# Tidying of semaphore waits: norm tiles on two engines, the causal conv loop, and the convolution FFN loop on the Vector engine

A Trainium2 kernel in raw Bass, reviewed for correctness before it was run.

## The reference

~~~python
import jax, jax.numpy as jnp
from jax import lax
import numpy as np
D_MODEL = 1024
BATCH = 1
SEQ = 512
DEPTH = 2
CHUNK = 64
N_EVEN = (DEPTH + 1) // 2
N_ODD = DEPTH // 2
D_MIX = D_MODEL
D_A = D_MIX // 2
A_HEADS = 8
A_HEAD_DIM = D_A // A_HEADS
A_CONV = 4
LRU_C = 8.0
D_B = D_MIX // 2
B_GROUPS = 8
B_GROUP_DIM = D_B // B_GROUPS
SGU_BLOCK = 128
N_HEADS = 16
HEAD_DIM = D_MODEL // N_HEADS
N_PREV_CHUNKS = 8
BAND = (N_PREV_CHUNKS + 1) * CHUNK
MAX_REL = 256
N_REL = 2 * MAX_REL + 1
D_FF = 2752
FFN_CONV = 3
EPS = 1e-6
NEG_INF = -1e30
kernel_name = "hybrid_rglru_sgu_bandattn_convffn"
def rms_norm(x, g):
    xf = x.astype(jnp.float32)
    y = xf * lax.rsqrt(jnp.mean(xf * xf, axis=-1, keepdims=True) + EPS)
    return (y * g.astype(jnp.float32)).astype(x.dtype)
def layer_norm(x, g, b):
    xf = x.astype(jnp.float32)
    mu = jnp.mean(xf, axis=-1, keepdims=True)
    xc = xf - mu
    var = jnp.mean(xc * xc, axis=-1, keepdims=True)
    y = xc * lax.rsqrt(var + EPS) * g.astype(jnp.float32) + b.astype(jnp.float32)
    return y.astype(x.dtype)
def causal_dwconv(x, w, b):
    k, c = w.shape
    y = lax.conv_general_dilated(
        x, w[:, None, :].astype(x.dtype), window_strides=(1,), padding=[(k - 1, 0)],
        dimension_numbers=('NWC', 'WIO', 'NWC'), feature_group_count=c)
    return y + b
def rg_lru(x, w_r, b_r, w_i, b_i, lam):
    bsz, s, _ = x.shape
    xh = x.reshape(bsz, s, A_HEADS, A_HEAD_DIM)
    r = jax.nn.sigmoid((jnp.einsum('bshi,hij->bshj', xh, w_r).reshape(bsz, s, D_A) + b_r).astype(jnp.float32))
    i = jax.nn.sigmoid((jnp.einsum('bshi,hij->bshj', xh, w_i).reshape(bsz, s, D_A) + b_i).astype(jnp.float32))
    log_a = -LRU_C * r * jax.nn.softplus(-lam.astype(jnp.float32))
    a = jnp.exp(log_a)
    u = jnp.sqrt(-jnp.expm1(2.0 * log_a)) * (i * x.astype(jnp.float32))
    def combine(left, right):
        a1, b1 = left
        a2, b2 = right
        return a1 * a2, a2 * b1 + b2
    _, h = lax.associative_scan(combine, (a, u), axis=1)
    return h.astype(x.dtype)
def spatial_gating(u, v, ln_g, ln_b, w_s, b_s):
    bsz, s, _ = v.shape
    v = layer_norm(v, ln_g, ln_b)
    nb = s // SGU_BLOCK
    vb = v.reshape(bsz, nb, SGU_BLOCK, B_GROUPS, B_GROUP_DIM)
    chunk_id = jnp.arange(SGU_BLOCK) // CHUNK
    mask = (chunk_id[:, None] >= chunk_id[None, :]).astype(w_s.dtype)
    w = w_s * mask[None]
    mixed = jnp.einsum('gij,bnjgc->bnigc', w, vb) + jnp.transpose(b_s)[None, None, :, :, None]
    return u * mixed.reshape(bsz, s, D_B)
def rglru_sgu_mixer(h, w_in, conv_w, conv_b, w_r, b_r, w_i, b_i, lam, ln_g, ln_b, w_s, b_s, w_out):
    z = h @ w_in
    a_x, a_g, b_u, b_v = jnp.split(z, 4, axis=-1)
    a_x = causal_dwconv(a_x, conv_w, conv_b)
    y_a = rg_lru(a_x, w_r, b_r, w_i, b_i, lam) * jax.nn.gelu(a_g)
    y_b = spatial_gating(jax.nn.gelu(b_u), jax.nn.gelu(b_v), ln_g, ln_b, w_s, b_s)
    return jnp.concatenate([y_a, y_b], axis=-1) @ w_out
def chunk_band_attention(h, w_qkv, rel_bias, w_o):
    bsz, s, _ = h.shape
    nc = s // CHUNK
    qkv = (h @ w_qkv).reshape(bsz, s, 3, N_HEADS, HEAD_DIM)
    q, k, v = qkv[:, :, 0], qkv[:, :, 1], qkv[:, :, 2]
    pad = N_PREV_CHUNKS * CHUNK
    kp = jnp.pad(k, ((0, 0), (pad, 0), (0, 0), (0, 0)))
    vp = jnp.pad(v, ((0, 0), (pad, 0), (0, 0), (0, 0)))
    qi = jnp.arange(CHUNK)
    ki = jnp.arange(BAND)
    rel = jnp.clip(pad + qi[:, None] - ki[None, :], -MAX_REL, MAX_REL) + MAX_REL
    bias = rel_bias[:, rel].astype(jnp.float32)
    scale = HEAD_DIM ** -0.5
    def one_chunk(c):
        start = c * CHUNK
        qc = lax.dynamic_slice_in_dim(q, start, CHUNK, axis=1)
        kc = lax.dynamic_slice_in_dim(kp, start, BAND, axis=1)
        vc = lax.dynamic_slice_in_dim(vp, start, BAND, axis=1)
        sc = jnp.einsum('bqhd,bkhd->bhqk', qc, kc).astype(jnp.float32) * scale + bias[None]
        valid = ki >= pad - start
        sc = jnp.where(valid[None, None, None, :], sc, NEG_INF)
        p = jax.nn.softmax(sc, axis=-1).astype(vc.dtype)
        return jnp.einsum('bhqk,bkhd->bqhd', p, vc)
    out = lax.map(one_chunk, jnp.arange(nc))
    out = jnp.moveaxis(out, 0, 1).reshape(bsz, s, D_MODEL)
    return out @ w_o
def conv_ffn(h, w_up, conv_w, conv_b, w_down):
    z = causal_dwconv(h @ w_up, conv_w, conv_b)
    g, u = jnp.split(z, 2, axis=-1)
    return (jax.nn.silu(g) * u) @ w_down
def setup_inputs(seed: int = 0) -> dict:
    key = jax.random.key(seed)
    ks = jax.random.split(key, 32)
    f32 = jnp.float32
    def nrm(k, shape, scale):
        return jax.random.normal(k, shape, f32) * scale
    def gain(k, shape):
        return 1.0 + 0.02 * jax.random.normal(k, shape, f32)
    x = jax.random.normal(ks[0], (BATCH, SEQ, D_MODEL), f32)
    norm_ab = gain(ks[1], (N_EVEN, D_MODEL))
    w_in_ab = nrm(ks[2], (N_EVEN, D_MODEL, 4 * D_A), D_MODEL ** -0.5)
    lru_conv_w = nrm(ks[3], (N_EVEN, A_CONV, D_A), A_CONV ** -0.5)
    lru_conv_b = nrm(ks[4], (N_EVEN, D_A), 0.02)
    lru_gate_r_w = nrm(ks[5], (N_EVEN, A_HEADS, A_HEAD_DIM, A_HEAD_DIM), A_HEAD_DIM ** -0.5)
    lru_gate_r_b = nrm(ks[6], (N_EVEN, D_A), 0.02)
    lru_gate_i_w = nrm(ks[7], (N_EVEN, A_HEADS, A_HEAD_DIM, A_HEAD_DIM), A_HEAD_DIM ** -0.5)
    lru_gate_i_b = nrm(ks[8], (N_EVEN, D_A), 0.02)
    a_pow = jax.random.uniform(ks[9], (N_EVEN, D_A), f32, minval=0.9, maxval=0.999)
    a_base = a_pow ** (1.0 / LRU_C)
    lru_lambda = jnp.log(a_base) - jnp.log1p(-a_base)
    sgu_ln_g = gain(ks[10], (N_EVEN, D_B))
    sgu_ln_b = nrm(ks[11], (N_EVEN, D_B), 0.02)
    sgu_w = nrm(ks[12], (N_EVEN, B_GROUPS, SGU_BLOCK, SGU_BLOCK), SGU_BLOCK ** -0.5)
    sgu_b = 1.0 + 0.02 * jax.random.normal(ks[13], (N_EVEN, B_GROUPS, SGU_BLOCK), f32)
    w_out_ab = nrm(ks[14], (N_EVEN, D_MIX, D_MODEL), D_MIX ** -0.5)
    norm_attn = gain(ks[15], (N_ODD, D_MODEL))
    w_qkv = nrm(ks[16], (N_ODD, D_MODEL, 3 * D_MODEL), D_MODEL ** -0.5)
    rel_bias = nrm(ks[17], (N_ODD, N_HEADS, N_REL), 0.1)
    w_o = nrm(ks[18], (N_ODD, D_MODEL, D_MODEL), D_MODEL ** -0.5)
    norm_ffn = gain(ks[19], (DEPTH, D_MODEL))
    ffn_w_up = nrm(ks[20], (DEPTH, D_MODEL, 2 * D_FF), D_MODEL ** -0.5)
    ffn_conv_w = nrm(ks[21], (DEPTH, FFN_CONV, 2 * D_FF), FFN_CONV ** -0.5)
    ffn_conv_b = nrm(ks[22], (DEPTH, 2 * D_FF), 0.02)
    ffn_w_down = nrm(ks[23], (DEPTH, D_FF, D_MODEL), D_FF ** -0.5)
    norm_final = gain(ks[24], (D_MODEL,))
    return {
        "x": x,
        "norm_ab": norm_ab, "w_in_ab": w_in_ab,
        "lru_conv_w": lru_conv_w, "lru_conv_b": lru_conv_b,
        "lru_gate_r_w": lru_gate_r_w, "lru_gate_r_b": lru_gate_r_b,
        "lru_gate_i_w": lru_gate_i_w, "lru_gate_i_b": lru_gate_i_b,
        "lru_lambda": lru_lambda,
        "sgu_ln_g": sgu_ln_g, "sgu_ln_b": sgu_ln_b, "sgu_w": sgu_w, "sgu_b": sgu_b,
        "w_out_ab": w_out_ab,
        "norm_attn": norm_attn, "w_qkv": w_qkv, "rel_bias": rel_bias, "w_o": w_o,
        "norm_ffn": norm_ffn, "ffn_w_up": ffn_w_up, "ffn_conv_w": ffn_conv_w,
        "ffn_conv_b": ffn_conv_b, "ffn_w_down": ffn_w_down,
        "norm_final": norm_final,
    }
def reference(x, norm_ab, w_in_ab, lru_conv_w, lru_conv_b, lru_gate_r_w, lru_gate_r_b,
              lru_gate_i_w, lru_gate_i_b, lru_lambda, sgu_ln_g, sgu_ln_b, sgu_w, sgu_b,
              w_out_ab, norm_attn, w_qkv, rel_bias, w_o, norm_ffn, ffn_w_up, ffn_conv_w,
              ffn_conv_b, ffn_w_down, norm_final):
    for layer in range(DEPTH):
        if layer % 2 == 0:
            e = layer // 2
            x = x + rglru_sgu_mixer(
                rms_norm(x, norm_ab[e]), w_in_ab[e], lru_conv_w[e], lru_conv_b[e],
                lru_gate_r_w[e], lru_gate_r_b[e], lru_gate_i_w[e], lru_gate_i_b[e],
                lru_lambda[e], sgu_ln_g[e], sgu_ln_b[e], sgu_w[e], sgu_b[e], w_out_ab[e])
        else:
            o = layer // 2
            x = x + chunk_band_attention(rms_norm(x, norm_attn[o]), w_qkv[o], rel_bias[o], w_o[o])
        x = x + conv_ffn(rms_norm(x, norm_ffn[layer]), ffn_w_up[layer], ffn_conv_w[layer],
                         ffn_conv_b[layer], ffn_w_down[layer])
    return rms_norm(x, norm_final)
_drawn_inputs = setup_inputs
def setup_inputs(seed=0):
    import zlib
    import numpy as np
    out = dict(_drawn_inputs(seed))
    spreads = {}
    factors = {'norm_ab': 3.057,
     'lru_gate_r_b': 8.0,
     'lru_gate_i_b': 8.0,
     'sgu_ln_g': 6.989,
     'sgu_ln_b': 6.815,
     'sgu_b': 6.027,
     'norm_attn': 8.0,
     'rel_bias': 6.536,
     'norm_ffn': 3.152,
     'ffn_conv_b': 3.122,
     'norm_final': 2.848}
    for name, (base, spread) in spreads.items():
        noise = np.random.default_rng([zlib.crc32(name.encode()), seed]).standard_normal(out[name].shape)
        drawn = base * np.exp(spread * noise) if base else spread * noise
        out[name] = __import__('jax').numpy.asarray(drawn.astype(out[name].dtype))
    for name, factor in factors.items():
        out[name] = (out[name] * factor).astype(out[name].dtype)
    return out
~~~

## The kernel before

This version passed the check below.

Parts that the change does not touch are left out, as marked.

~~~python
from contextlib import ExitStack
import numpy as np
import concourse.bass as bass
from concourse import mybir
F32 = mybir.dt.float32
F32R = mybir.dt.float32r
ACT = mybir.ActivationFunctionType
ALU = mybir.AluOpType
P = 128
D = 1024
T = 512
KT = D // P
CHUNK = 64
HEADS, HD = 16, 64
PAIRS = HEADS // 2
MAX_REL = 256
D_A = 512
MT_A = D_A // P
A_CONV = 4
GROUPS = 8
D_FF = 2752
FF_PAIRS = D_FF // P
FF_TAIL = D_FF - FF_PAIRS * P
FF_KT = FF_PAIRS + 1
EPS = 1e-6
MASKED = 1e30
RAW = 6
RING = 3
UNIT = KT * P
U_AX, U_BV, U_GATES, U_BU, U_AG0, U_SGU, U_AG1 = 0, 4, 8, 9, 13, 14, 15
U_OUT = 18
U_UP = [U_OUT + KT, 0]
U_DOWN = [U_UP[0] + 2 * FF_PAIRS + 1, 0]
U_QKV = U_DOWN[0] + 3 * KT
U_WO = U_QKV + 3 * PAIRS
U_UP[1] = U_WO + KT
U_DOWN[1] = U_UP[1] + 2 * FF_PAIRS + 1
UNITS = U_DOWN[1] + 3 * KT
DOWN_KT = [8, 8, FF_KT - 16]
N_NORMS = 5
C_GAIN = 0
C_FFN = C_GAIN + N_NORMS * KT
FFN_COLS = FF_KT * 8
C_LRU = C_FFN + 2 * FFN_COLS
N_PARAMS = C_LRU + MT_A * 8
EXT = T + P
EXT_CLIP = T - MAX_REL - 1
STAT_BANK = 7
MIX_BANKS = [0, 1, 2, 5]
SIDE_BANKS = [6, 7, 3, 4]
UP_BANKS = [0, 1, 2, 5, 6, 7]
ATT_PROJ_BANKS = [0, 1]
SCORE_BANKS = [2, 3, 4]
TR_BANKS = [7, 6]
AV_BANK = 5
RES_BANKS = [[3, 4], [3, 4], [0, 1], [3, 4]]
Y_ORDER = [0, 4, 5, 6, 7, 1, 2, 3]
SCORE_GROUPS = [[(3, 0)], [(2, 0), (0, 384)], [(1, 0)]]
P_OFF = [0, 128, 384, 768]
P_COLS = 1280
TR_GROUPS = [[(0, 0), (1, 0), (2, 0), (3, 0)], [(1, 1), (2, 1), (3, 1), (3, 3)], [(2, 2), (3, 2)]]
TR_OFF = [0, 512, 1024]
KEY_OFF = [0, 512, 1024, 896]
class Steps:
# ... lines 65 to 68 left out
    def leave(self, turns):
        assert self.n - self.at == self.per, (self.n - self.at, self.per)
        self.n, self.turn = self.at + turns * self.per, None
    def value(self):
        return self.n if self.turn is None else self.turn * self.per + self.n
def trunk(nc, x_in, weights, params, rel_rev, ln_g, ln_b, sgu_b, out):
    ctx = ExitStack()
    with ctx:
        def persistent(name, shape, dt):
            return ctx.enter_context(nc.sbuf_tensor(name, shape, dt))
        def sem(name):
            return ctx.enter_context(nc.semaphore(name))
# ... lines 81 to 108 left out
        with ExitStack() as phase:
            def mixer(name, shape, dt):
                return phase.enter_context(nc.sbuf_tensor(name, shape, dt))
# ... lines 112 to 129 left out
        with ExitStack() as phase:
            def ffn_mem(name, shape, dt):
                return phase.enter_context(nc.sbuf_tensor(name, shape, dt))
            ah = ffn_mem("ah", [P, FF_KT, T], F32R)
            al = ffn_mem("al", [P, FF_KT, T], F32R)
            ub = [ffn_mem(f"ub{i}", [P, 2 + T], F32) for i in range(2)]
            cg = ffn_mem("cg", [P, T], F32)
            cu = ffn_mem("cu", [P, T], F32)
        with ExitStack() as phase:
            def att_mem(name, shape, dt):
                return phase.enter_context(nc.sbuf_tensor(name, shape, dt))
# ... lines 141 to 155 left out
        bank = [ctx.enter_context(nc.psum_tensor(f"bank{i}", [P, T], F32)) for i in range(8)]
        ext_d = nc.dram_tensor("ext_scratch", (HEADS, EXT), F32).ap()
        bias_d = nc.dram_tensor("bias_scratch", (HEADS, P, T), F32).ap()
# ... lines 159 to 163 left out
        w_hi, w_lo, w_used = sem("w_hi"), sem("w_lo"), sem("w_used")
        x_ready, x_hi, x_lo, x_sq, x_acc = (sem(n) for n in ("x_ready", "x_hi", "x_lo", "x_sq", "x_acc"))
        acc_hi, acc_lo, stat_mm, root_done, rstd_done = (
            sem(n) for n in ("acc_hi", "acc_lo", "stat_mm", "root_done", "rstd_done"))
        dve_step, pool_step = sem("dve_step"), sem("pool_step")
        const_done, ident_done, maskt_done, ext_done = (
            sem(n) for n in ("const_done", "ident_done", "maskt_done", "ext_done"))
        lam_abs, lam_exp, mix_free, ax_conv, ax_hi, ax_lo, gelu_v = (
            sem(n) for n in ("lam_abs", "lam_exp", "mix_free", "ax_conv", "ax_hi", "ax_lo", "gelu_v"))
        gates_mm, gate_sig, ix_done, tanh_done, expm_done, expm_root = (
            sem(n) for n in ("gates_mm", "gate_sig", "ix_done", "tanh_done", "expm_done", "expm_root"))
        tr_mm, ln_var_done, ln_root, ln_norm, ln_affine, v_hi, v_lo = (
            sem(n) for n in ("tr_mm", "ln_var_done", "ln_root", "ln_norm", "ln_affine", "v_hi", "v_lo"))
        sgu_masked, sgu_mm, sgu_free, gelu_u, gelu_g, y_prod, y_hi, y_lo = (
            sem(n) for n in ("sgu_masked", "sgu_mm", "sgu_free", "gelu_u", "gelu_g", "y_prod", "y_hi", "y_lo"))
        up_free, conv_done, silu_done, prod_done, act_hi, act_lo = (
            [sem(f"{n}{layer}") for layer in range(2)]
            for n in ("up_free", "conv_done", "silu_done", "prod_done", "act_hi", "act_lo"))
        qkv_out, qk_hi, qk_lo, score_mm, score_out, exp_done, p_norm = (
            sem(n) for n in ("qkv_out", "qk_hi", "qk_lo", "score_mm", "score_out", "exp_done", "p_norm"))
        ptr_mm, ptr_hi, ptr_lo, av_mm, o_hi, o_lo, rsum_inv = (
            sem(n) for n in ("ptr_mm", "ptr_hi", "ptr_lo", "av_mm", "o_hi", "o_lo", "rsum_inv"))
        out_dve, out_pool = sem("out_dve"), sem("out_pool")
        def gain(norm, m):
            return par[:, bass.ds(m + (C_GAIN + norm * KT), 1)] if not isinstance(m, int) \
                else par[:, C_GAIN + norm * KT + m:C_GAIN + norm * KT + m + 1]
        def lru_par(m, k):
            return par[:, C_LRU + 8 * m + k:C_LRU + 8 * m + k + 1]
        def tile_of(buf, m):
            return buf[:, m] if isinstance(m, int) else buf[:, bass.ds(m, 1), :]
        block = ctx.enter_context(nc.Block())
        @block.sync
        def _(sp):
            def load_unit(c, turn=0):
                n = c + RAW * turn
                if c >= RAW or not isinstance(turn, int):
                    sp.wait_ge(w_lo, n - (RAW - 1))
                at = weights[n] if isinstance(n, int) else weights[bass.ds(n, 1)].rearrange("u p c -> (u p) c")
                sp.dma_start(raw[:, c % RAW, :], at).then_inc(raw_in[c % RAW], 16)
            sp.dma_start(par[:], params).then_inc(par_in, 16)
            for i in range(4):
# ... lines 205 to 232 left out
            for m in range(KT):
                if m % 2 == 0:
                    sp.wait_ge(out_dve, m // 2 + 1)
                else:
                    sp.wait_ge(out_pool, m // 2 + 1)
                sp.dma_start(out[:, m], x[:, m]).then_inc(out_done, 16)
# ... lines 239 to 267 left out
            pool.wait_ge(sgu_masked, 1)
            split_lo(U_AG0)
            pool.wait_ge(ln_in, 16 * 4)
            for n in range(4):
                pool.wait_ge(ln_norm, n + 1)
                link(nc.gpsimd.tensor_tensor(vg[:, n], vg[:, n], lng[:], ALU.mult))
                nc.gpsimd.tensor_tensor(vg[:, n], vg[:, n], lnb[:], ALU.add).then_inc(ln_affine, 1)
            for c in range(U_SGU, 3 * RAW):
                split_lo(c)
            with pool.Fori(0, UNITS // RAW - 3) as turn:
                for c in range(3 * RAW, 4 * RAW):
                    split_lo(c, turn)
            pool.wait_ge(rstd_done, 5)
            pool.wait_ge(x_hi, 5 * KT)
            for m in range(1, KT, 2):
                nc.gpsimd.tensor_tensor(x[:, m], x[:, m], rstd[:], ALU.mult).then_inc(out_pool, 1)
        @block.scalar
        def _(act):
            def split_hi(c, turn=0):
                if c >= UNITS:
                    return
                act.wait_ge(raw_in[c % RAW], 16 * (c // RAW + 1) + 16 * turn)
                if c == U_SGU:
                    act.wait_ge(sgu_masked, 1)
                if c >= RING:
                    act.wait_ge(w_used, c - (RING - 1) + RAW * turn)
                nc.scalar.activation(wh[:, c % RING].rearrange("p k c -> p (k c)"), raw[:, c % RAW],
                                     ACT.Copy).then_inc(w_hi, 1)
            def norm_tile(norm, m, even):
                xm = tile_of(x, m)
                act.wait_ge(x_acc, norm * KT + m - 1) if not (norm == 0 and isinstance(m, int) and m < 2) else None
                if norm < 4:
                    nc.scalar.activation(tile_of(xh, m), xm, ACT.Copy, scale=gain(norm, m)).then_inc(x_hi, 1)
                nc.scalar.activation(tile_of(sq, even) if isinstance(m, int) else sq[:, even:even + 1, :],
                                     xm, ACT.Square).then_inc(x_sq, 1)
                if norm == 4:
                    nc.scalar.activation(xm, xm, ACT.Copy, scale=gain(norm, m)).then_inc(x_hi, 1)
            def statistics(norm):
                act.wait_ge(x_acc, (norm + 1) * KT)
                nc.scalar.activation(acch[:], acc[:], ACT.Copy).then_inc(acc_hi, 1)
                act.wait_ge(stat_mm, norm + 1)
                nc.scalar.activation(root, bank[STAT_BANK][:], ACT.Sqrt, bias=eps).then_inc(root_done, 1)
            def preload(func):
                nc.scalar.activation(idle2, idle, func)
            act.wait_ge(par_in, 16)
            act.wait_ge(const_done, 3)
            act.wait_ge(lam_abs, 1)
            nc.scalar.activation(ln_tmp, ln_var, ACT.Exp, scale=-1.0).then_inc(lam_exp, 1)
            for m in range(KT):
                if m % 2 == 0:
                    act.wait_ge(x_in_sem[m // 2], 16)
                norm_tile(0, m, m % 2)
                if m in (0, 2, 4):
                    split_hi(m // 2)
            statistics(0)
            for m in range(MT_A):
                split_hi(U_AX + m + 3)
                act.wait_ge(ax_conv, m + 1)
                nc.scalar.activation(mxh[:, m], axc[:, m], ACT.Copy).then_inc(ax_hi, 1)
            for m in range(MT_A):
                split_hi(U_BV + m + 3)
                act.wait_ge(mix_free, MT_A + m + 1)
                nc.scalar.activation(vg[:, m], vg[:, m], ACT.Gelu_apprx_tanh).then_inc(gelu_v, 1)
            for item in range(2 * MT_A):
                m = item // 2
                if item < 2 * MT_A - 1:
                    act.wait_ge(gates_mm, item + 1)
                else:
                    act.wait_ge(w_used, U_GATES + 1)
                nc.scalar.activation((expm if item % 2 else rec)[:, m], bank[SIDE_BANKS[item % 4]][:],
                                     ACT.Sigmoid, bias=lru_par(m, 5 + item % 2)).then_inc(gate_sig, 1)
            split_hi(U_GATES + 3)
# ... lines 340 to 364 left out
            def split_y(s):
                act.wait_ge(y_prod, s + 1)
                src = rec if Y_ORDER[s] < MT_A else vg
                nc.scalar.activation(yh[:, Y_ORDER[s]], src[:, Y_ORDER[s] % MT_A], ACT.Copy).then_inc(y_hi, 1)
            gelu_gate(0)
# ... lines 370 to 384 left out
            def ffn(layer):
                preload(ACT.Silu)
                base = U_UP[layer]
                def gate_up(j, turn):
                    split_hi(base + 2 * j + 3, turn)
                    act.wait_ge(conv_done[layer], 2 * j + 1 + RAW * turn)
                    nc.scalar.activation(cg[:], cg[:], ACT.Silu).then_inc(silu_done[layer], 1)
                    split_hi(base + 2 * j + 4, turn)
                    act.wait_ge(prod_done[layer], j + 1 + 3 * turn)
                    nc.scalar.activation(tile_of(ah, j + 3 * turn), cu[:] if isinstance(turn, int) else
                                         cu[:].rearrange("p (a t) -> p a t", a=1), ACT.Copy).then_inc(act_hi[layer], 1)
                with act.Fori(0, FF_PAIRS // 3) as turn:
                    for j in range(3):
                        gate_up(j, turn)
                split_hi(base + 2 * FF_PAIRS + 3)
                act.wait_ge(conv_done[layer], 2 * FF_PAIRS + 1)
                nc.scalar.activation(cg[0:FF_TAIL], cg[0:FF_TAIL], ACT.Silu).then_inc(silu_done[layer], 1)
                act.wait_ge(prod_done[layer], FF_KT)
                nc.scalar.activation(ah[0:FF_TAIL, FF_PAIRS], cu[0:FF_TAIL], ACT.Copy).then_inc(act_hi[layer], 1)
                base = U_DOWN[layer]
                stage = 1 + 2 * layer
# ... lines 406 to 424 left out
            def load_bias(c, turn=0):
                pair2 = 2 * c + 4 * turn
                if c >= 2:
                    act.wait_ge(score_out, 8 * (c - 1) + 16 * turn)
                src = bias_d[pair2:pair2 + 2] if isinstance(turn, int) else bias_d[bass.ds(pair2, 2)]
                act.dma_start(bias[:, c % 2], src.rearrange("h p t -> p h t")).then_inc(bias_in[c % 2], 16)
            def split_qk(c, turn, which):
                act.wait_ge(qkv_out, 3 * c + which + 1 + 6 * turn)
                nc.scalar.activation((kh if which else qh)[:, c % 2], (k_sb if which else q_sb)[:],
                                     ACT.Copy).then_inc(qk_hi, 1)
            def exponentials(c, turn, hh):
# ... lines 436 to 441 left out
            def split_transposed(c, turn, t):
# ... lines 443 to 447 left out
                hh, g = (t - 1) // 3, (t - 1) % 3
                if g == 0 and (c >= 1 or not isinstance(turn, int)):
                    act.wait_ge(av_mm, 2 * c + hh - 1 + 4 * turn)
                n = P * len(TR_GROUPS[g])
                nc.scalar.activation(pth[:, hh, TR_OFF[g]:TR_OFF[g] + n], src[:, 0:n], ACT.Copy).then_inc(ptr_hi, 1)
            def split_o(c, turn, hh):
                act.wait_ge(av_mm, 2 * c + hh + 1 + 4 * turn)
                half = slice(HD * hh, HD * hh + HD)
                pair = c + 2 * turn
                dst = oh[half, pair] if isinstance(turn, int) else oh[half, bass.ds(pair, 1), :]
                src = bank[AV_BANK][half, :]
                nc.scalar.activation(dst, src if isinstance(turn, int) else src.rearrange("p (a t) -> p a t", a=1),
                                     ACT.Copy).then_inc(o_hi, 1)
            def attend(c, turn, following):
# ... lines 462 to 483 left out
            split_hi(U_QKV + 3)
            split_qk(0, 0, 0)
            split_hi(U_QKV + 4)
            split_qk(0, 0, 1)
            split_hi(U_QKV + 5)
            attend(0, 0, True)
            attend(1, 0, True)
            with act.Fori(0, PAIRS // 2 - 2) as turn:
                attend(2, turn, True)
                attend(3, turn, True)
            attend(PAIRS - 2, 0, True)
            attend(PAIRS - 1, 0, False)
            residual_tiles(U_WO, 2)
            ffn(1)
        @block.vector
        def _(dve):
            steps = Steps(dve_step)
            def link(ins):
                ins.then_inc(dve_step, 1)
                steps.n += 1
                dve.wait_ge(dve_step, steps.value())
            stt = nc.vector.scalar_tensor_tensor
            tt = nc.vector.tensor_tensor
            ts = nc.vector.tensor_scalar
            def norm_tile(norm, m, even):
                if norm < 4:
                    dve.wait_ge(x_hi, norm * KT + m + 1)
                    stt(tile_of(xl, m), tile_of(x, m), gain(norm, m), tile_of(xh, m),
                        ALU.mult, ALU.subtract).then_inc(x_lo, 1)
                dve.wait_ge(x_sq, norm * KT + m + 1)
                dve.wait_ge(x_acc, norm * KT + m)
                tt(acc[:], acc[:], sq[:, even], ALU.add).then_inc(x_acc, 1)
            def statistics(norm):
                dve.wait_ge(acc_hi, norm + 1)
                tt(accl[:], acc[:], acch[:], ALU.subtract).then_inc(acc_lo, 1)
                dve.wait_ge(root_done, norm + 1)
                link(nc.vector.reciprocal(rstd[:], root))
                link(tt(newt, rstd[:], rstd[:], ALU.mult))
                link(stt(newt, bank[STAT_BANK][:], EPS, newt, ALU.add, ALU.mult))
                link(ts(newt, newt, -0.5, 1.5, ALU.mult, ALU.add))
                tt(rstd[:], rstd[:], newt, ALU.mult).then_inc(rstd_done, 1)
                dve.wait_ge(rstd_done, norm + 1)
                if norm < 4:
                    link(nc.vector.memset(acc[:], 0.0))
            lam = par[:, C_LRU:C_LRU + 8 * MT_A].rearrange("p (m k) -> p m k", k=8)[:, :, 7]
            dve.wait_ge(par_in, 16)
            link(ts(ln_rstd, lam, -1.0, None, ALU.mult))
            tt(ln_var, lam, ln_rstd, ALU.max).then_inc(lam_abs, 1)
            dve.wait_ge(lam_exp, 1)
            link(ts(ln_var, ln_tmp, 2.0, None, ALU.add))
            link(nc.vector.reciprocal(ln_var, ln_var))
            link(tt(ln_tmp, ln_tmp, ln_var, ALU.mult))
            link(tt(ln_var, ln_tmp, ln_tmp, ALU.mult))
            link(ts(lru_rate, ln_var, 1.0 / 17, None, ALU.mult))
            for k in range(15, 2, -2):
                link(stt(lru_rate, lru_rate, 1.0 / k, ln_var, ALU.add, ALU.mult))
            link(stt(lru_rate, lru_rate, 1.0, ln_tmp, ALU.add, ALU.mult))
            link(ts(ln_rstd, ln_rstd, 0.0, None, ALU.max))
            link(stt(lru_rate, lru_rate, 2.0, ln_rstd, ALU.mult, ALU.add))
            link(ts(lru_rate, lru_rate, -8.0, None, ALU.mult))
            assert steps.n == LRU_STEPS, steps.n
            link(nc.vector.memset(acc[:], 0.0))
            link(nc.vector.memset(axp[:, 0:A_CONV - 1], 0.0))
            for m in range(KT):
                norm_tile(0, m, m % 2)
            dve.wait_ge(rel_in, 16)
            link(ts(ext[:, 0:EXT_CLIP], relt[:, 0:1].to_broadcast([HEADS, EXT_CLIP]), -1.0, None, ALU.mult))
            ts(ext[:, EXT_CLIP:EXT], relt[:, 0:EXT - EXT_CLIP], -1.0, None, ALU.mult).then_inc(ext_done, 1)
            statistics(0)
            def scaled_out(unit, dst):
                proj = {U_AX: 0, U_BV: MT_A}
                index = unit if unit < U_GATES else unit - 1 if unit <= U_AG0 else unit - 2
                dve.wait_ge(w_used, unit + 1)
                tt(dst, bank[MIX_BANKS[index % 4]][:], rstd[:], ALU.mult).then_inc(mix_free, 1)
                dve.wait_ge(mix_free, index + 1)
            def conv_lo(m):
                dve.wait_ge(ax_hi, m + 1)
                tt(mxl[:, m], axc[:, m], mxh[:, m], ALU.subtract).then_inc(ax_lo, 1)
            for m in range(MT_A):
                dve.wait_ge(ax_conv, m)
                scaled_out(U_AX + m, axp[:, A_CONV - 1:])
                link(ts(axc[:, m], axp[:, 3:3 + T], lru_par(m, 3), lru_par(m, 4), ALU.mult, ALU.add))
                link(stt(axc[:, m], axp[:, 2:2 + T], lru_par(m, 2), axc[:, m], ALU.mult, ALU.add))
                link(stt(axc[:, m], axp[:, 1:1 + T], lru_par(m, 1), axc[:, m], ALU.mult, ALU.add))
                stt(axc[:, m], axp[:, 0:T], lru_par(m, 0), axc[:, m], ALU.mult, ALU.add).then_inc(ax_conv, 1)
                if m:
                    conv_lo(m - 1)
            conv_lo(MT_A - 1)
            for m in range(MT_A):
                scaled_out(U_BV + m, vg[:, m])
            for m in range(MT_A):
                dve.wait_ge(gate_sig, 2 * m + 2)
                tt(axc[:, m], axc[:, m], expm[:, m], ALU.mult).then_inc(ix_done, 1)
            for m in range(MT_A):
                dve.wait_ge(tanh_done, m + 1)
                link(tt(rec[:, m], decay[:, m], decay[:, m], ALU.mult))
                stt(expm[:, m], rec[:, m], 1.0, expm[:, m], ALU.add, ALU.mult).then_inc(expm_done, 1)
            for n in range(4):
                dve.wait_ge(tr_mm, n + 1)
                link(nc.vector.bn_stats(bn6[:, n], bank[SIDE_BANKS[n]][:]))
                link(nc.vector.bn_aggr(ln_mv[:, n], bn6[:, n]))
            ts(ln_var, ln_mv[:, :, 1], EPS, None, ALU.add).then_inc(ln_var_done, 1)
            dve.wait_ge(ln_root, 1)
            link(nc.vector.reciprocal(ln_rstd, ln_rstd))
            link(tt(ln_tmp, ln_rstd, ln_rstd, ALU.mult))
            link(tt(ln_tmp, ln_tmp, ln_var, ALU.mult))
            link(ts(ln_tmp, ln_tmp, -0.5, 1.5, ALU.mult, ALU.add))
            link(tt(ln_rstd, ln_rstd, ln_tmp, ALU.mult))
            for n in range(4):
                ts(vg[:, n], bank[SIDE_BANKS[n]][:], ln_mv[:, n, 0:1], ln_rstd[:, n:n + 1],
# ... lines 594 to 613 left out
            def gated(m):
                scaled_out(U_AG0 if m == 0 else U_AG1 + m - 1, axp[:, 0:T])
                dve.wait_ge(gelu_g, m + 1)
                tt(rec[:, m], rec[:, m], axp[:, 0:T], ALU.mult).then_inc(y_prod, 1)
            def y_split_lo(s):
                src = rec if Y_ORDER[s] < MT_A else vg
                dve.wait_ge(y_hi, s + 1)
                tt(yl[:, Y_ORDER[s]], src[:, Y_ORDER[s] % MT_A], yh[:, Y_ORDER[s]], ALU.subtract).then_inc(y_lo, 1)
            gated(0)
            y_split_lo(0)
            for gp in range(GROUPS // 2):
                for half in range(2):
                    item = 2 * gp + half
                    if item < GROUPS - 1:
                        dve.wait_ge(sgu_mm, item + 1)
                    else:
                        dve.wait_ge(w_used, U_SGU + 1)
                    ps = bank[SIDE_BANKS[item % 4]][:].rearrange("p (n g i) -> p n g i", n=2, g=2)
                    for g in range(2):
                        rows = slice(64 * g, 64 * g + 64)
                        ins = tt(vg[rows, gp, half * 256:half * 256 + 256].rearrange("p (n i) -> p n i", n=2),
                                 ps[rows, :, g, :], sgb[rows, gp:gp + 1, :].to_broadcast([64, 2, P]), ALU.add)
                        if g:
                            ins.then_inc(sgu_free, 1)
                        else:
                            link(ins)
                dve.wait_ge(sgu_free, 2 * gp + 2)
                dve.wait_ge(gelu_u, gp + 1)
                tt(vg[:, gp], vg[:, gp], gu[:, gp], ALU.mult).then_inc(y_prod, 1)
                if gp:
                    y_split_lo(gp)
            y_split_lo(4)
            for m in range(1, MT_A):
                gated(m)
                y_split_lo(4 + m)
            def residual_tiles(first_unit, stage):
                for m in range(KT):
                    dve.wait_ge(w_used, first_unit + m + 1)
                    tt(x[:, m], x[:, m], bank[RES_BANKS[stage][m % 2]][:], ALU.add).then_inc(x_ready, 1)
                    norm_tile(stage + 1, m, m % 2)
                statistics(stage + 1)
            def ffn(layer):
                base = U_UP[layer]
                for b in ub:
                    link(nc.vector.memset(b[:, 0:2], 0.0))
                def conv(t, turn, u, c, at, written=0):
                    dve.wait_ge(w_used, base + t + 1 + RAW * turn)
                    tt(u[:, 2:], bank[UP_BANKS[t % 6]][:], rstd[:], ALU.mult).then_inc(up_free[layer], 1)
                    dve.wait_ge(up_free[layer], t + 1 + RAW * turn)
                    tap = [par[:, bass.ds(at + k, 1)] if not isinstance(at, int) else par[:, at + k:at + k + 1]
                           for k in range(4)]
                    dve.wait_ge(act_lo[layer], written)
                    link(ts(c[:], u[:, 2:2 + T], tap[2], tap[3], ALU.mult, ALU.add))
                    link(stt(c[:], u[:, 1:1 + T], tap[1], c[:], ALU.mult, ALU.add))
                    stt(c[:], u[:, 0:T], tap[0], c[:], ALU.mult, ALU.add).then_inc(conv_done[layer], 1)
                cols = C_FFN + layer * FFN_COLS
                with dve.Fori(0, FF_PAIRS // 3) as turn:
                    steps.enter(turn, 12)
                    for j in range(3):
                        conv(2 * j, turn, ub[0], cg, cols + 8 * j + 24 * turn)
                        conv(2 * j + 1, turn, ub[1], cu, cols + 8 * j + 4 + 24 * turn,
                             j + 3 * turn)
                        dve.wait_ge(silu_done[layer], j + 1 + 3 * turn)
                        dve.wait_ge(conv_done[layer], 2 * j + 2 + 6 * turn)
                        tt(cu[:], cg[:], cu[:], ALU.mult).then_inc(prod_done[layer], 1)
                        dve.wait_ge(act_hi[layer], j + 1 + 3 * turn)
                        pair = j + 3 * turn
                        tt(al[:, bass.ds(pair, 1), :], cu[:].rearrange("p (a t) -> p a t", a=1),
                           ah[:, bass.ds(pair, 1), :], ALU.subtract).then_inc(act_lo[layer], 1)
                    steps.leave(FF_PAIRS // 3)
                conv(2 * FF_PAIRS, 0, ub[0], cg, cols + 8 * FF_PAIRS, FF_PAIRS)
                dve.wait_ge(conv_done[layer], 2 * FF_PAIRS + 1)
                link(nc.vector.tensor_copy(cu[0:FF_TAIL], cg[FF_TAIL:P]))
                dve.wait_ge(silu_done[layer], FF_KT)
                tt(cu[0:FF_TAIL], cg[0:FF_TAIL], cu[0:FF_TAIL], ALU.mult).then_inc(prod_done[layer], 1)
                dve.wait_ge(act_hi[layer], FF_KT)
                tt(al[0:FF_TAIL, FF_PAIRS], cu[0:FF_TAIL], ah[0:FF_TAIL, FF_PAIRS],
                   ALU.subtract).then_inc(act_lo[layer], 1)
                stage = 1 + 2 * layer
                base_d = U_DOWN[layer]
                with dve.Fori(0, KT // 2) as turn:
                    for mm in range(2):
                        dve.wait_ge(w_used, base_d + 3 * mm + 3 + RAW * turn)
                        xm = x[:, bass.ds(mm + 2 * turn, 1), :]
                        tt(xm, xm, bank[RES_BANKS[stage][mm]][:].rearrange("p (a t) -> p a t", a=1),
                           ALU.add).then_inc(x_ready, 1)
                        norm_tile(stage + 1, mm + 2 * turn, mm)
                statistics(stage + 1)
            residual_tiles(U_OUT, 0)
            ffn(0)
            def qkv_evacuate(c, turn, which):
                dve.wait_ge(w_used, U_QKV + 3 * c + which + 1 + RAW * turn)
                ps = bank[ATT_PROJ_BANKS[(c + which) % 2]]
                if which == 0:
                    stt(q_sb[:], ps[:], -(HD ** -0.5), rstd[:], ALU.mult, ALU.mult).then_inc(qkv_out, 1)
                else:
                    tt((k_sb, v_sb)[which - 1][:], ps[:], rstd[:], ALU.mult).then_inc(qkv_out, 1)
            def qk_split_lo(c, turn, which):
                dve.wait_ge(qk_hi, 2 * c + which + 1 + 4 * turn)
                hi, lo, src = (kh, kl, k_sb) if which else (qh, ql, q_sb)
                tt(lo[:, c % 2], src[:], hi[:, c % 2], ALU.subtract).then_inc(qk_lo, 1)
            def scores(c, turn, hh):
                head = 2 * c + hh
                s = 0
                if hh == 0:
                    dve.wait_ge(bias_in[c % 2], 16 * (c // 2 + 1) + 16 * turn)
                if c >= 1 or not isinstance(turn, int):
                    dve.wait_ge(ptr_mm, 7 * (c - 1) + 3 * hh + 4 + 14 * turn)
                for g, group in enumerate(SCORE_GROUPS):
# ... lines 723 to 732 left out
            def normalise(c, turn, hh):
                head = 2 * c + hh
                for s, i in enumerate((3, 2, 0, 1)):
# ... lines 736 to 739 left out
                    blk = p_sb[:, hh, P_OFF[i]:P_OFF[i] + P * (i + 1)]
                    ts(blk, blk, r, None, ALU.mult).then_inc(p_norm, 1)
            def transposed_split_lo(c, turn, t):
                dve.wait_ge(ptr_hi, 7 * c + t + 1 + 14 * turn)
# ... lines 744 to 751 left out
            def o_split_lo(c, turn, hh):
                dve.wait_ge(o_hi, 2 * c + hh + 1 + 4 * turn)
                half = slice(HD * hh, HD * hh + HD)
                pair = c + 2 * turn
                src = bank[AV_BANK][half, :]
                if isinstance(turn, int):
                    tt(ol[half, pair], src, oh[half, pair], ALU.subtract).then_inc(o_lo, 1)
                else:
                    tt(ol[half, bass.ds(pair, 1), :], src.rearrange("p (a t) -> p a t", a=1),
                       oh[half, bass.ds(pair, 1), :], ALU.subtract).then_inc(o_lo, 1)
            def attend(c, turn, following):
                transposed_split_lo(c, turn, 0)
# ... lines 764 to 800 left out
        def _(pe):
            def product(dst, w_hi_part, w_lo_part, m_hi, m_lo, first, last):
                nc.tensor.matmul(dst, w_hi_part, m_hi, start=first, stop=False)
                nc.tensor.matmul(dst, w_hi_part, m_lo, start=False, stop=False)
                return nc.tensor.matmul(dst, w_lo_part, m_hi, start=False, stop=last)
            def tiles(dst, unit, ks, first, last, src=(None, None)):
                mh, ml = src
                slot = unit % RING
                for n, k in enumerate(ks):
                    ins = product(dst, wh[:, slot, k], wl[:, slot, k], mh[:, k], ml[:, k],
                                  first and n == 0, last and n == len(ks) - 1)
                return ins
            def whole(unit, b, turn=0, src=None):
                pe.wait_ge(w_lo, unit + 1 + RAW * turn)
                tiles(bank[b][:], unit, range(KT), True, True, src or (xh, xl)).then_inc(w_used, 1)
            def first_units(unit, banks, norm):
                a, b = bank[banks[0]][:], bank[banks[1]][:]
                src = (xh, xl)
                pe.wait_ge(w_lo, unit + 1)
                for k in range(KT - 1):
                    pe.wait_ge(x_lo, norm * KT + k + 1)
                    tiles(a, unit, [k], k == 0, False, src)
                pe.wait_ge(w_lo, unit + 2)
                tiles(b, unit + 1, range(4), True, False, src)
                statistics(norm)
                tiles(b, unit + 1, range(4, KT - 1), False, False, src)
                pe.wait_ge(x_lo, (norm + 1) * KT)
                tiles(a, unit, [KT - 1], False, True, src).then_inc(w_used, 1)
                tiles(b, unit + 1, [KT - 1], False, True, src).then_inc(w_used, 1)
            def statistics(norm):
                pe.wait_ge(acc_lo, norm + 1)
                nc.tensor.matmul(bank[STAT_BANK][:], mean_w[:], acch[:], start=True, stop=False)
                nc.tensor.matmul(bank[STAT_BANK][:], mean_w[:], accl[:], start=False, stop=True).then_inc(stat_mm, 1)
            pe.wait_ge(const_done, 3)
            first_units(U_AX, MIX_BANKS, 0)
            for c in range(2, U_GATES):
                if c >= 4:
# ... lines 838 to 841 left out
            for item in range(2 * MT_A):
# ... lines 843 to 850 left out
                ins = product(bank[SIDE_BANKS[item % 4]][:], wh[:, slot, k], wl[:, slot, k],
                              mxh[:, m], mxl[:, m], True, True)
                ins.then_inc(w_used if item == 2 * MT_A - 1 else gates_mm, 1)
            pe.wait_ge(ident_done, 1)
            pe.wait_ge(gelu_v, MT_A)
# ... lines 856 to 866 left out
            for item in range(GROUPS):
# ... lines 868 to 870 left out
                if item < 4:
                    pe.wait_ge(ln_norm, item + 1)
                else:
                    pe.wait_ge(sgu_free, item - 3)
                for n in range(2):
                    ins = product(bank[SIDE_BANKS[item % 4]][:, 256 * n:256 * n + 256],
                                  mxh[:, 2 * half + n, P * gp:P * gp + P], mxl[:, 2 * half + n, P * gp:P * gp + P],
                                  wh[:, slot, 2 * gp:2 * gp + 2].rearrange("p a b -> p (a b)"),
                                  wl[:, slot, 2 * gp:2 * gp + 2].rearrange("p a b -> p (a b)"), True, True)
                ins.then_inc(w_used if item == GROUPS - 1 else sgu_mm, 1)
            for c in range(U_AG1, U_OUT):
                pe.wait_ge(mix_free, c - 2 - 3)
# ... lines 883 to 899 left out
            def ffn(layer):
# ... lines 901 to 904 left out
                for t in range(2, 6):
                    if t == 5:
                        pe.wait_ge(rstd_done, 2 + 2 * layer)
                    whole(base + t, UP_BANKS[t])
                with pe.Fori(0, FF_PAIRS // 3 - 1) as turn:
                    for t in range(6):
                        pe.wait_ge(up_free[layer], t + 1 + 6 * turn)
                        whole(base + 6 + t, UP_BANKS[t], turn)
                pe.wait_ge(up_free[layer], 2 * FF_PAIRS - 5)
                whole(base + 2 * FF_PAIRS, UP_BANKS[0])
                stage = 1 + 2 * layer
                base = U_DOWN[layer]
                with pe.Fori(0, KT // 2) as turn:
                    for mm in range(2):
                        dst = bank[RES_BANKS[stage][mm]][:]
                        pe.wait_ge(x_ready, stage * KT + mm - 1 + 2 * turn)
                        for u in range(3):
# ... lines 922 to 924 left out
                            for k in range(DOWN_KT[u]):
                                kt = 8 * u + k
                                rows = P if kt < FF_PAIRS else FF_TAIL
                                if mm == 0:
                                    pe.wait_ge(act_lo[layer], kt + 1)
                                ins = product(dst, wh[0:rows, slot, k], wl[0:rows, slot, k],
                                              ah[0:rows, kt], al[0:rows, kt], kt == 0, kt == FF_KT - 1)
# ... lines 932 to 1028 left out
LRU_STEPS = 17
# ... lines 1030 to 1068 left out
def kernel(**inputs):
# ... lines 1070 to 1086 left out
    args = [nc.dram_tensor(n, v.shape, mybir.dt.from_np(v.dtype), kind="ExternalInput").ap()
            for n, v in arrays.items()]
    out = nc.dram_tensor("out", (P, KT, T), F32, kind="ExternalOutput").ap()
# ... lines 1090 to 1093 left out
~~~

## The change

The edit removes waits that ask a semaphore to reach zero, drops an unused local, and rewrites a conditional expression used as a statement into a plain `if`. In the FFN it removes the `written` argument of `conv`. The guard that keeps the Vector engine from overwriting `cu` while the low-part subtract still reads it now sits once, directly after that subtract. Results and schedule are meant to stay the same, with fewer instructions and simpler code.

~~~diff
--- before.py
+++ after.py
@@ -294,9 +294,10 @@
                 nc.scalar.activation(wh[:, c % RING].rearrange("p k c -> p (k c)"), raw[:, c % RAW],
                                      ACT.Copy).then_inc(w_hi, 1)
             def norm_tile(norm, m, even):
                 xm = tile_of(x, m)
-                act.wait_ge(x_acc, norm * KT + m - 1) if not (norm == 0 and isinstance(m, int) and m < 2) else None
+                if norm or m >= 2:
+                    act.wait_ge(x_acc, norm * KT + m - 1)
                 if norm < 4:
                     nc.scalar.activation(tile_of(xh, m), xm, ACT.Copy, scale=gain(norm, m)).then_inc(x_hi, 1)
                 nc.scalar.activation(tile_of(sq, even) if isinstance(m, int) else sq[:, even:even + 1, :],
                                      xm, ACT.Square).then_inc(x_sq, 1)
@@ -510,9 +511,10 @@
                     dve.wait_ge(x_hi, norm * KT + m + 1)
                     stt(tile_of(xl, m), tile_of(x, m), gain(norm, m), tile_of(xh, m),
                         ALU.mult, ALU.subtract).then_inc(x_lo, 1)
                 dve.wait_ge(x_sq, norm * KT + m + 1)
-                dve.wait_ge(x_acc, norm * KT + m)
+                if norm or m:
+                    dve.wait_ge(x_acc, norm * KT + m)
                 tt(acc[:], acc[:], sq[:, even], ALU.add).then_inc(x_acc, 1)
             def statistics(norm):
                 dve.wait_ge(acc_hi, norm + 1)
                 tt(accl[:], acc[:], acch[:], ALU.subtract).then_inc(acc_lo, 1)
@@ -550,18 +552,18 @@
             link(ts(ext[:, 0:EXT_CLIP], relt[:, 0:1].to_broadcast([HEADS, EXT_CLIP]), -1.0, None, ALU.mult))
             ts(ext[:, EXT_CLIP:EXT], relt[:, 0:EXT - EXT_CLIP], -1.0, None, ALU.mult).then_inc(ext_done, 1)
             statistics(0)
             def scaled_out(unit, dst):
-                proj = {U_AX: 0, U_BV: MT_A}
                 index = unit if unit < U_GATES else unit - 1 if unit <= U_AG0 else unit - 2
                 dve.wait_ge(w_used, unit + 1)
                 tt(dst, bank[MIX_BANKS[index % 4]][:], rstd[:], ALU.mult).then_inc(mix_free, 1)
                 dve.wait_ge(mix_free, index + 1)
             def conv_lo(m):
                 dve.wait_ge(ax_hi, m + 1)
                 tt(mxl[:, m], axc[:, m], mxh[:, m], ALU.subtract).then_inc(ax_lo, 1)
             for m in range(MT_A):
-                dve.wait_ge(ax_conv, m)
+                if m:
+                    dve.wait_ge(ax_conv, m)
                 scaled_out(U_AX + m, axp[:, A_CONV - 1:])
                 link(ts(axc[:, m], axp[:, 3:3 + T], lru_par(m, 3), lru_par(m, 4), ALU.mult, ALU.add))
                 link(stt(axc[:, m], axp[:, 2:2 + T], lru_par(m, 2), axc[:, m], ALU.mult, ALU.add))
                 link(stt(axc[:, m], axp[:, 1:1 + T], lru_par(m, 1), axc[:, m], ALU.mult, ALU.add))
@@ -655,34 +657,33 @@
             def ffn(layer):
                 base = U_UP[layer]
                 for b in ub:
                     link(nc.vector.memset(b[:, 0:2], 0.0))
-                def conv(t, turn, u, c, at, written=0):
+                def conv(t, turn, u, c, at):
                     dve.wait_ge(w_used, base + t + 1 + RAW * turn)
                     tt(u[:, 2:], bank[UP_BANKS[t % 6]][:], rstd[:], ALU.mult).then_inc(up_free[layer], 1)
                     dve.wait_ge(up_free[layer], t + 1 + RAW * turn)
                     tap = [par[:, bass.ds(at + k, 1)] if not isinstance(at, int) else par[:, at + k:at + k + 1]
                            for k in range(4)]
-                    dve.wait_ge(act_lo[layer], written)
                     link(ts(c[:], u[:, 2:2 + T], tap[2], tap[3], ALU.mult, ALU.add))
                     link(stt(c[:], u[:, 1:1 + T], tap[1], c[:], ALU.mult, ALU.add))
                     stt(c[:], u[:, 0:T], tap[0], c[:], ALU.mult, ALU.add).then_inc(conv_done[layer], 1)
                 cols = C_FFN + layer * FFN_COLS
                 with dve.Fori(0, FF_PAIRS // 3) as turn:
                     steps.enter(turn, 12)
                     for j in range(3):
                         conv(2 * j, turn, ub[0], cg, cols + 8 * j + 24 * turn)
-                        conv(2 * j + 1, turn, ub[1], cu, cols + 8 * j + 4 + 24 * turn,
-                             j + 3 * turn)
+                        conv(2 * j + 1, turn, ub[1], cu, cols + 8 * j + 4 + 24 * turn)
                         dve.wait_ge(silu_done[layer], j + 1 + 3 * turn)
                         dve.wait_ge(conv_done[layer], 2 * j + 2 + 6 * turn)
                         tt(cu[:], cg[:], cu[:], ALU.mult).then_inc(prod_done[layer], 1)
                         dve.wait_ge(act_hi[layer], j + 1 + 3 * turn)
                         pair = j + 3 * turn
                         tt(al[:, bass.ds(pair, 1), :], cu[:].rearrange("p (a t) -> p a t", a=1),
                            ah[:, bass.ds(pair, 1), :], ALU.subtract).then_inc(act_lo[layer], 1)
+                        dve.wait_ge(act_lo[layer], pair + 1)
                     steps.leave(FF_PAIRS // 3)
-                conv(2 * FF_PAIRS, 0, ub[0], cg, cols + 8 * FF_PAIRS, FF_PAIRS)
+                conv(2 * FF_PAIRS, 0, ub[0], cg, cols + 8 * FF_PAIRS)
                 dve.wait_ge(conv_done[layer], 2 * FF_PAIRS + 1)
                 link(nc.vector.tensor_copy(cu[0:FF_TAIL], cg[FF_TAIL:P]))
                 dve.wait_ge(silu_done[layer], FF_KT)
                 tt(cu[0:FF_TAIL], cg[0:FF_TAIL], cu[0:FF_TAIL], ALU.mult).then_inc(prod_done[layer], 1)
~~~

## The check

The check is the build for the chip, then a run in the instruction-level simulator with its race detector on. The run must end, and the outputs must be finite and agree with the reference within bounds. The ways it can end:

A. it passes
B. a data race: two accesses to the same memory (SBUF, PSUM or DRAM) that nothing orders, a PSUM bank conflict among them
C. a semaphore race: a wait that different increments can meet, or an increment or clear that is not ordered with a wait and can change what the wait sees
D. deadlock or hang: instructions wait on each other for ever, whether the build finds the cycle, the simulator stops, or the run times out
E. NaN or inf turns up in an output or on the way
F. wrong values: finite, but they differ from the reference by more than the check allows
G. a read of memory that was never written or still holds another tile's data, or an access out of bounds
H. the build refuses the kernel: no space, an operand or instruction that the hardware rules do not allow, or a check of the builder such as low-precision accumulation
I. the chip stops the program with an error

## The review, before the run

**FFN guard on `cu` (highest risk).** The subtract `tt(al[:, bass.ds(pair, 1), :], cu..., ah..., ALU.subtract)` reads `cu` and increments `act_lo[layer]`. The next writer of `cu` is `link(ts(c[:], ...))` in the following `conv(2 * j + 1, ...)`.
- The old code waited inside that conv for `act_lo >= j + 3 * turn`. That value means all earlier pairs are finished.
- The new code waits right after the subtract with `dve.wait_ge(act_lo[layer], pair + 1)`, where `pair = j + 3 * turn`.
- In trip 0 the new waits are 1, 2, 3. The old ones were 0, 1, 2, each placed one pair later, so the 0 fell on the first pair and needed nothing.
- Across the back edge, j=2 of trip t waits for 3t+3. The old j=0 of trip t+1 waited for 3(t+1). The number is the same and it now comes earlier in one in-order stream.
- With `FF_PAIRS` = 21 there are seven trips, and the last wait is 2+18+1 = 21.

**Tail.** `conv(2 * FF_PAIRS, ...)` used to wait for 21, to protect `tensor_copy(cu[0:FF_TAIL], ...)`. The final loop wait already reached 21. The tail subtract raises `act_lo` to 22, which the PE's `kt + 1` waits need for `FF_KT` = 22.

**Deadlock.** Only the Vector engine's own subtracts increment `act_lo` in the code shown. The subtract's prerequisite, `act_hi >= j + 1 + 3 * turn`, is waited on just before it, as in the old code. The new wait therefore needs only an instruction already issued and cannot close a cycle. The next pair's `up_free` increments, which PE waits for, come behind it in the Vector stream, but the subtract it waits for is already issued, so it does not hold PE for ever.

**Other FFN buffers.**
- `cg`: the product reads it and increments `prod_done`. ScalarE waits for that before `act_hi`, and the Vector engine waits for `act_hi` before the next conv writes `cg`.
- `ub[0]`: its last read increments `conv_done` 2j+1, which ScalarE awaits before `silu_done`. The Vector engine waits for `silu_done`.
- `ub[1]`: `conv_done >= 2 * j + 2 + 6 * turn` covers it.
- None of these leaned on the removed wait. In `conv(2 * j)` it was `act_lo >= 0`.

**Step accounting.** `steps.enter(turn, 12)` counts links: two per conv, two convs, three pairs, which is 12. The new wait is not a link, so the assertion in `leave` still holds.

**Expressions.** `pair + 1` has the same form as `j + 1 + 3 * turn`, already used for `silu_done` and `act_hi`. No new kind of register value appears.

**Callers of `conv`.** All three are visible, and none still passes the removed argument.

**ScalarE `norm_tile`.** `if norm or m >= 2` skips exactly norm 0 with m 0 and 1, as before. For norm ≥ 1 the `or` short-circuits, so a loop expression for `m` is never compared. Norm 0 is called only from `for m in range(KT)`.

**Vector `norm_tile`.** `if norm or m` drops only `x_acc >= 0`. The first accumulate into `acc` is ordered after `link(nc.vector.memset(acc[:], 0.0))`, and `sq` is guarded by `x_sq >= 1`. Expression values of `m` occur only with norm ≥ 1, so no symbolic truth value is taken.

**`ax_conv`.** Only the m = 0 wait for zero goes. The `axp` pad memset is linked, and m ≥ 1 still waits for the previous conv to finish reading `axp`.

**`proj`.** It was local to `scaled_out` and never read.

**Semaphore race.** The `act_lo` increments come from one engine, with a wait between successive ones.

**Numerics, banks, shapes, uninitialised reads.** No compute instruction, operand or PSUM bank changes.

**Least trusted place.** The trailing `dve.wait_ge(act_lo[layer], pair + 1)` deserves the least trust, because it takes over two former waits across the loop back edge and into the tail. The numbers above close it: every former nonzero wait is met earlier with an equal value.

Chances: A 95%, B 1.5%, C 1%, D 1%, E 0.2%, F 0.5%, G 0.2%, H 0.5%, I 0.1%.

Forecast: A.

## The result

The version passed the check.

## Which parts matter

Each of these was run through the same check:

- the change without its part at lines 298 to 298 (from `act.wait_ge(x_acc, norm * KT + m - 1) if not (norm == 0 and isinstance`) of the kernel before: passed the check
- the change without its part at lines 514 to 514 (from `dve.wait_ge(x_acc, norm * KT + m)`) of the kernel before: passed the check
- the change without its part at lines 554 to 563 (from `proj = {U_AX: 0, U_BV: MT_A}`) of the kernel before: passed the check

## Why

Of the waits it touches, the change keeps or moves every one that could block and removes the ones for zero. The FFN loop is the one place where a useful wait moves.

**`cu` in the FFN loop.** The subtract `tt(al[:, bass.ds(pair, 1), :], cu...` reads `cu` and raises `act_lo[layer]`.
- The next writer of `cu` is the first `link(ts(c[:], ...))` of the following odd conv. The old code waited inside that conv for `j + 3 * turn`. The new code waits right after the subtract with `dve.wait_ge(act_lo[layer], pair + 1)`.
- In trip 0 the new values are 1, 2, 3. At j=2 of trip t the value is 3t+3, which the old code asked for at j=0 of trip t+1.
- `FF_PAIRS // 3` is 7 trips, so the last wait is for 21. That is what the tail conv used to request before `tensor_copy(cu[0:FF_TAIL], cg[FF_TAIL:P])` overwrites `cu`.
- ScalarE also reads `cu`, for its copy into `ah`. The unchanged wait on `act_hi[layer]` orders that read before any later write.

Two slips were close by.
- With `pair + 2`, the wait would come before the next pair's subtract in the same Vector stream, and that subtract is the next instruction to raise `act_lo`. The engine would wait for its own later work and hang (not run).
- With `pair` alone, the wait would not cover the subtract just issued, and no explicit `act_lo` wait would order that read before the next write of `cu` (not run). Other waits lie between the two, so whether the race detector would object is open.

**`sq` on ScalarE.** Tile m overwrites the `sq` half that the accumulate of tile m-2 reads. That accumulate brings `x_acc` to `norm * KT + m - 1`, the value waited for. In norm 0, tiles 0 and 1 have no earlier reader, and `if norm or m >= 2` skips exactly those. Writing `m > 2` would have let tile 2 overwrite `sq` half 0 with no wait for the first accumulate (not run).

**`acc` on the Vector engine.** `if norm or m` drops only a wait for `x_acc` to reach 0. The first accumulate follows the linked `memset` of `acc`. Testing `norm` first also means a loop expression `m` is not used as a truth value in norms 1 to 4.

**`axp` in the causal conv.** Only the m=0 wait for zero goes. From m=1 on, `dve.wait_ge(ax_conv, m)` still holds `scaled_out` back until the previous conv has finished reading `axp`. The local `proj` has no reader in `scaled_out`.

**Counts.** The moved wait is not a `link`, so `steps.enter(turn, 12)` still matches two links in each of two convs for three pairs.

**What the runs show.** The full change passed. It also passed three more times, leaving out in turn the ScalarE `norm_tile` part, the Vector `norm_tile` part, and the part with `proj` and `ax_conv`. Each of those parts can therefore stand in its old form, one at a time, and the rest of the change still passes this check.

No run leaves out only the FFN part. Its equivalence rests on the counting above, on the pass of the whole, and on the pass of the version before. No run removes the `act_lo` guard altogether, so the evidence does not settle whether the check needs it. The new wait also stalls the Vector engine sooner, ahead of the next pair's even conv. Its effect on time is not shown.

## On a chip

The simulator pass does not show that the chip orders the same accesses, nor what the earlier stall costs there. The Trainium skill, page "VectorE: DVE Perf Modes", says the pipeline drain does not by itself make a same-engine read-after-write safe; a semaphore is one of the remedies it measured. It reports no measurement of one instruction overwriting what an earlier one reads, which is the hazard that the `act_lo` guard covers on `cu`, so for that case the explicit `act_lo` wait is the ordering the code states directly.

## The review in hindsight

The forecast was right. The deciding step was comparing the old and new `act_lo` values across the back edge: "The old j=0 of trip t+1 waited for 3(t+1). The number is the same and it now comes earlier in one in-order stream." Together with the count of 21 at the tail, this closed the only part where a wait that can block had moved. The deadlock argument was sound too, since the subtract comes before the wait in the same stream and its own prerequisites were unchanged.

One small flaw lies in the statement of intent, which says the schedule is meant to stay the same. The review itself found that the wait comes earlier, so the Vector engine can no longer start the next even conv before the subtract has finished. The check does not measure this, so the forecast is unaffected.

## What to carry to other kernels

When a guard moves from just before a buffer's next write to just after its last read, list the wait values trip by trip. Include the back edge and the code after the loop, and confirm that each old nonzero value is still waited for, after the read it guards and no later in the stream than before. Where the waiting engine itself raises the semaphore, check that the instruction which brings it to the new value comes before the wait in that stream. Before dropping a wait for zero, work out which trips produce it, and check that the condition skips exactly those trips.
